# A change to a kernel

A Trainium2 kernel in raw Bass. Each change is traced through the code before it is run; then its result is given, and at the end why.

## The inputs

From the reference program:

~~~python
D_MODEL = 1024
BATCH = 1
SEQ = 256
DEPTH = 2
N_MIXERS = 2
N_SB_LAYERS = (DEPTH + 1) // 2
N_MLA_LAYERS = DEPTH // 2
Q_BLOCK = 128
EPS = 1e-6
SB_HEADS = 16
SB_HEAD_DIM = D_MODEL // SB_HEADS
MLA_HEADS = 16
MLA_Q_LORA = 256
MLA_KV_LORA = 128
MLA_NOPE_DIM = 64
MLA_ROPE_DIM = 32
MLA_V_DIM = 64
ROPE_THETA = 10000.0
D_FF = 2816
FFN_RESIDUAL_WEIGHT = 0.5
N_NORMS_PER_LAYER = 6
N_A_LAYERS = DEPTH // 2
N_B_LAYERS = DEPTH - N_A_LAYERS
M_HEADS = 4
M_DV = D_MODEL // M_HEADS
M_DK = M_DV // 2
M_CHUNK = 64
GATE_CAP = 15.0
M_QK_W = M_HEADS * M_DK
M_V_W = M_HEADS * M_DV
M_IN_COLS = 2 * M_QK_W + 2 * M_V_W + 2 * M_HEADS
M_SPLITS = [M_QK_W, 2 * M_QK_W, 2 * M_QK_W + M_V_W, 2 * M_QK_W + 2 * M_V_W, 2 * M_QK_W + 2 * M_V_W + M_HEADS]
A_HEAD_DIM = 64
A_Q_HEADS = D_MODEL // A_HEAD_DIM
A_KV_HEADS = 4
A_GROUP = A_Q_HEADS // A_KV_HEADS
WINDOW = 128
ROPE_DIM = A_HEAD_DIM // 4
ROPE_THETA_2 = 500000.0
D_FF_2 = 4 * D_MODEL
PLE_DIM = 256
LN_EPS = 1e-5
def setup_inputs(seed=0):
    out = dict(first_inputs(seed))
    for name, value in second_inputs(seed + 1).items():
        if name != "x":
            out[name + "_2"] = value
    return out
def setup_inputs(seed=0):
    import zlib
    import numpy as np
    out = dict(_drawn_inputs(seed))
    spreads = {}
    factors = {'a_b_igate_2': 64.0,
     'a_head_norm_g_2': 36.907,
     'kv_b_2': 8.0,
     'b_b_q_2': 50.167,
     'b_sinks_2': 8.0,
     'b_b_o_2': 4.262,
     'ple_b_gate_2': 8.0}
    for name, (base, spread) in spreads.items():
        noise = np.random.default_rng([zlib.crc32(name.encode()), seed]).standard_normal(out[name].shape)
        drawn = base * np.exp(spread * noise) if base else spread * noise
        out[name] = __import__('jax').numpy.asarray(drawn.astype(out[name].dtype))
    for name, factor in factors.items():
        out[name] = (out[name] * factor).astype(out[name].dtype)
    return out
~~~

## The kernel

This version passes the check below. Parts that the changes do not touch are left out, as marked.

~~~python
from contextlib import ExitStack
import numpy as np
import concourse.bass as bass
from concourse import mybir
F32 = mybir.dt.float32
F32R = mybir.dt.float32r
I32 = mybir.dt.int32
ALU = mybir.AluOpType
ACT = mybir.ActivationFunctionType
AX = mybir.AxisListType
P = 128
S = 256
T = S // P
D = 1024
KD = D // P
BANK = 512
RAW = 2
RING = 4
UNIT = 2048
# ... lines 20 to 26 left out
HEADS = 16
HD = 64
PAIRS = HEADS // 2
QB = 3 * P
NG = 12 * KD + 3
Q_LORA, KV_LORA, ROPE, NOPE = 256, 128, 32, 64
MLA_IN = Q_LORA + KV_LORA + ROPE
MLA_W = NOPE + ROPE
# ... lines 35 to 38 left out
M_DV = 256
# ... lines 40 to 62 left out
def build(nc, a, out):
    ctx = ExitStack()
    with ctx:
# ... lines 66 to 72 left out
        xTh, xTl = xT[:, 0], xT[:, 1]
        raw = sb("weights_raw", [P, RAW, UNIT])
        whi = sb("weights_high", [P, RING, UNIT], F32R)
        wlo = sb("weights_low", [P, RING, UNIT], F32R)
# ... lines 77 to 86 left out
        with nc.sbuf_tensor("work_front", [P, 9216], F32), nc.sbuf_tensor("softplus_halves", [P, 2, 4, QB], F32R) as halves, \
                nc.sbuf_tensor("exact_masks", [P, 4, P], F32R) as sb_masks:
# ... lines 89 to 109 left out
        wk = ctx.enter_context(nc.psum_tensor("wk", [P, 4, BANK], F32))
        landed = [sem(f"unit_landed_{s}") for s in range(RAW + 1)]
        high_ready = sem("unit_high_ready")
# ... lines 113 to 116 left out
        unit_done = sem("unit_done")
# ... lines 118 to 180 left out
        def row_vectors(name, n):
            return {"ffn": lambda: [g[n // 2, 1 + 4 * (n % 2)]], "sb": lambda: [g[0, 3]], "mla": lambda: [g[1, 3]],
                    "mlstm": lambda: [a["a_head_norm_g_2"][0], a["mix_ln_g_2"][0], a["mix_ln_b_2"][0]],
                    "swa": lambda: [a["kv_b_2"], a["b_b_q_2"][0], a["b_b_o_2"][0], a["mix_ln_g_2"][1], a["mix_ln_b_2"][1]],
                    "mlp": lambda: [a["mlp_ln_g_2"][n], a["mlp_ln_b_2"][n]], "ple": lambda: [a["ple_b_gate_2"][n]]}[name]()
        VECTORS = [(v, s, j) for s, name in enumerate(STAGES)
                   for j, v in enumerate(row_vectors(name, STAGES[:s].count(name)))]
        plan, at = [], 0
        for n, name in enumerate(STAGES):
            plan.append((name, at, STAGES[:n].count(name)))
            at += STAGE_UNITS[name]
        TOTAL = at
        spare = work[:, 10240:10240 + UNIT]
        def spare_free(u):
            for name, U, _ in plan:
                if name in ("sb", "mla", "mlstm") and U - 3 <= u < U + STAGE_UNITS[name] + 4:
                    return False
            return True
        raw_at, raw_turn, raw_before = [], [], []
        held = [[] for _ in range(RAW + 1)]
        for u in range(TOTAL):
# ... lines 202 to 205 left out
            raw_at.append(s)
            raw_turn.append(len(held[s]))
        def ring(tensor, u):
            if tensor is raw:
                return raw[:, raw_at[u], :] if raw_at[u] < RAW else spare
            return tensor[:, u % RING, :]
        def slot(tensor, u, k):
            return ring(tensor, u).rearrange("p (k n) -> p k n", k=k)
        NARROW = {}
        for name, U, _ in plan:
            if name == "mla":
                NARROW.update({U: (4, MLA_IN), U + 1: (4, MLA_IN), U + 3: (2, BANK)})
            if name == "mlstm":
                NARROW[U + 4] = (8, 2 * M_HEADS)
        def part(tensor, u):
            if u not in NARROW:
                return ring(tensor, u)
            k, n = NARROW[u]
            return slot(tensor, u, k)[:, :, 0:n]
        def turned_hidden(groups, j):
            return acc[:, 0, BANK:D] if groups == 1 else wk[:, 2 + j, :]
        def joined(b):
            return wk[:, b:b + 2, :].rearrange("p h (c s) -> p h s c", c=2)
# ... lines 229 to 238 left out
        def column_half(c):
            return slice(c * BANK, (c + 1) * BANK)
# ... lines 241 to 253 left out
        mla_q = work[:, 0:3072].rearrange("p (t h w) -> p t h w", t=T, h=HEADS)
        mla_qT = work[0:MLA_W, 3072:7168].rearrange("p (h s) -> p h s", s=S)
        mla_kT = work[0:MLA_W, 7168:11264].rearrange("p (h s) -> p h s", s=S)
# ... lines 257 to 290 left out
        sin1 = trig[:, 0:32].rearrange("p (t n) -> p t n", t=T)
        sin2 = trig[:, 32:48].rearrange("p (t n) -> p t n", t=T)
        cos1 = trig[:, 48:80].rearrange("p (t n) -> p t n", t=T)
        cos2 = trig[:, 80:96].rearrange("p (t n) -> p t n", t=T)
        NMAX, SUMS, RECIP, SINKX, SMALL = range(5)
        ATT = ("rows_kept_v", "roped", "fill_ready", "fill_a", "fill_v", "v_kept", "scores_ready",
               "max_ready", "probs_ready", "probs_turned", "probs_kept", "out_ready", "sum_read")
        mla_s = {n: sem("mla_" + n) for n in ATT + ("in_ready", "q_rows", "v_first", "k_copied", "squares", "c_scaled", "c_read",
                                                    "c_rows", "cq_turned", "k_kept", "ckv_turned", "cq_high", "ckv_high", "cq_kept",
                                                    "ckv_kept")}
        swa_s = {n: sem("swa_" + n) for n in ATT + ("scores_read", "roped_v", "sink_exp")}
# ... lines 302 to 312 left out
        def rope(E, order, rows, sin, cos, n, at, tiles=range(T)):
            heads = rows.shape[2]
            shape = [P, T, heads, n]
            size = T * heads * n
            prods = [work[:, at + j * size:at + (j + 1) * size]
                     .rearrange("p (t h n) -> p t h n", t=T, h=heads) for j in range(4)]
            x1, x2 = rows[:, :, :, 0:n], rows[:, :, :, n:2 * n]
            for t in tiles:
                c = cos[:, t, :].unsqueeze(1).broadcast_to([P, heads, n])
                s_ = sin[:, t, :].unsqueeze(1).broadcast_to([P, heads, n])
                for dst, src, by in ((0, x1, c), (1, x2, s_), (2, x2, c), (3, x1, s_)):
                    last = E.tensor_tensor(prods[dst][:, t], src[:, t], by, ALU.mult)
                    if not (t == tiles[-1] and dst == 3):
                        order.count(last)
            order.link(last)
            for t in tiles:
                last = E.tensor_tensor(x1[:, t], prods[0][:, t], prods[1][:, t], ALU.subtract)
                order.count(last)
                last = E.tensor_tensor(x2[:, t], prods[2][:, t], prods[3][:, t], ALU.add)
                if t < tiles[-1]:
                    order.count(last)
            return last
# ... lines 335 to 340 left out
        def _(sp):
# ... lines 342 to 440 left out
        def _(pool):
# ... lines 442 to 458 left out
            for col, theta, width in ((0, 10000.0, ROPE), (16, 500000.0, ROPE2)):
                for j, f in enumerate(inverse_frequencies(theta, width)):
                    ins = nc.gpsimd.memset(inv_freq[:, col + j:col + j + 1], float(f))
# ... lines 462 to 506 left out
            def vectors(upto):
                while sent[0] < min(upto, len(VECTORS)):
                    n = sent[0]
                    if n >= 3:
                        _, s, j = VECTORS[n - 3]
# ... lines 512 to 531 left out
        def _(pe):
            def wait_unit(u):
                pe.wait_ge(unit_ready, u + 1)
            def product(dst, left, right, first, last):
                (lh, ll), (rh, rl) = left, right
                nc.tensor.matmul(dst, lh, rh, start=first, stop=False)
                nc.tensor.matmul(dst, lh, rl, start=False, stop=False)
                return nc.tensor.matmul(dst, ll, rh, start=False, stop=last)
# ... lines 540 to 571 left out
            def pair_rows(dst, b, t, weights, k0):
                r = slice(t * P, (t + 1) * P)
                wait_turned(b, t, turned_high)
                for k in (2 * b, 2 * b + 1):
                    wh, wl = weights(k - k0)
# ... lines 577 to 584 left out
            def half_up(u, h, bank):
                wh, wl = slot(whi, u, 8), slot(wlo, u, 8)
# ... lines 587 to 595 left out
            def joined_half(u, h, bank):
                wh, wl = slot(whi, u, 8), slot(wlo, u, 8)
# ... lines 598 to 610 left out
            def high_rows(dst, t, weights, pairs, k0):
                r = slice(t * P, (t + 1) * P)
                for b in pairs:
                    wait_turned(b, t, turned_high)
                    for k in (2 * b, 2 * b + 1):
                        wh, wl = weights(k - k0)
# ... lines 617 to 626 left out
            def group_piece(u, j, apart):
                wh, wl = slot(whi, u + j, 8), slot(wlo, u + j, 8)
                return (lambda t: acc[:, t, j * apart:j * apart + GW]), (lambda k: (wh[:, k, :], wl[:, k, :])), range(KD // 2), 0
            def tile_piece(u, j, dst, n):
                wh, wl = slot(whi, u + j, 4), slot(wlo, u + j, 4)
# ... lines 632 to 661 left out
            def open_joint(u, turn_second):
                both = slice(u % RING, u % RING + 2)
                wh = whi[:, both, :].rearrange("p u (k n) -> p k u n", k=8)
                wl = wlo[:, both, :].rearrange("p u (k n) -> p k u n", k=8)
# ... lines 666 to 681 left out
            def down_tile(u, b, t, first, last):
                wh, wl = slot(whi, u, 2), slot(wlo, u, 2)
# ... lines 684 to 709 left out
            def row_tile(u, dst, k0, t, n):
                wh, wl = slot(whi, u, 4), slot(wlo, u, 4)
# ... lines 712 to 758 left out
            def ffn(U, H, turn_second, between):
# ... lines 760 to 771 left out
                for r in range(2, FG):
                    gate, up, _ = ffn_units(U, r)
# ... lines 774 to 812 left out
            def sb_stage(U, turn_second):
                row_product(U, lambda t, c: acc[:, t, c * BANK:(c + 1) * BANK], turn_second=turn_second)
                def group(n, half):
# ... lines 816 to 819 left out
                    wh, wl = slot(whi, U + 4 + n, 8), slot(wlo, U + 4 + n, 8)
# ... lines 821 to 826 left out
                def out_tile(u, c, k0, t):
                    wait_unit(u)
                    wh, wl = slot(whi, u, 4), slot(wlo, u, 4)
# ... lines 830 to 896 left out
                for t in range(T):
                    pe.wait_ge(sbs["out_kept"], PAIRS - 1 + t)
# ... lines 899 to 909 left out
            def attention(name, sm, scores, between, turn_late=None):
                late = name == "swa"
                def turn_probs(h):
                    pe.wait_ge(sm["probs_ready"], h + 1)
                    if h >= 2:
                        pe.wait_ge(sm["probs_kept"], h - 1)
                    for b in range(3):
                        mm = nc.tensor.transpose(wk[:, 2 + h % 2, b * P:(b + 1) * P], raised(name, h)[:, b * P:(b + 1) * P],
                                                 ident[:, :])
                    mm.then_inc(sm["probs_turned"], 1)
                def v(h, t):
                    if late:
                        g = KV_HEADS + head(name, h) // (HEADS // KV_HEADS)
                        return swa_kv[:, t, g * HD:(g + 1) * HD]
                    return mla_v[:, t, h * HD:(h + 1) * HD]
                def values(h):
                    pe.wait_ge(sm["probs_kept"], h + 1)
                    if name == "mla" and h == 0:
                        pe.wait_ge(sm["v_kept"], 2)
                    if late and h == 8:
                        pe.wait_ge(sm["fill_a"], 3)
                        pe.wait_ge(sm["fill_v"], 2)
                    n = head(name, h)
                    c = slice(n * HD, (n + 1) * HD)
                    p = probs_T[:, h % 2, :]
                    nc.tensor.matmul(acc[:, 0, c], p[:, 0:P], v(h, 0), start=True, stop=True)
                    nc.tensor.matmul(acc[:, 1, c], p[:, P:S], v(h, 0), start=True, stop=False)
                    nc.tensor.matmul(acc[:, 1, c], p[:, S:QB], v(h, 1), start=False, stop=True).then_inc(sm["out_ready"], 1)
                scores(0)
                if not late:
                    scores(1)
                between()
                for h in range(HEADS):
                    if late and h % 2 == 0 and h + 2 < HEADS:
                        scores(h // 2 + 1)
                    if not late and h + 2 < HEADS:
                        scores(h + 2)
                    turn_probs(h)
                    if h:
                        values(h - 1)
                    if late and h == 4:
                        turn_late()
                    if h == HEADS - 4:
                        turn_half(name, 0)
                values(HEADS - 1)
            def fill_free(sm, f):
                if f >= 4:
                    kept = (f - 4) // 2 + 1
                    pe.wait_ge(sm["fill_a" if f % 2 == 0 else "fill_v"], kept)
            def mla_stage(U, turn_second):
# ... lines 960 to 974 left out
                def q_tile(u, t, dsts):
                    wait_unit(u)
                    wh, wl = slot(whi, u, 2), slot(wlo, u, 2)
# ... lines 978 to 986 left out
                    for k in range(2):
                        for c, dst in enumerate(dsts):
                            mm = nc.tensor.matmul(dst, xTl[:, k, r], wh[:, k, c * BANK:(c + 1) * BANK], start=False, stop=k == 1)
# ... lines 990 to 1014 left out
                turn_ckv(0)
                turn_cq(1)
                q_rest(0).then_inc(mla_s["q_rows"], 1)
                q_first(1).then_inc(unit_done, 1)
                turn_ckv(1)
                q_rest(1).then_inc(unit_done, 1)
# ... lines 1021 to 1036 stand in the diff
                    wh, wl = slot(whi, u, HEADS), slot(wlo, u, HEADS)
                    r = slice(t * P, (t + 1) * P)
                    for c in range(2):
                        h = slice(8 * c, 8 * c + 8)
                        mm = product(acc[:, t, c * BANK:(c + 1) * BANK], (xTh[:, 2, r], xTl[:, 2, r]),
# ... lines 1042 to 1054 stand in the diff
                def scores(h):
                    s = wk[:, h % 2, :]
                    if h < 2:
                        pe.wait_ge(mla_s["fill_v" if h else "fill_a"], 4)
                    else:
                        pe.wait_ge(mla_s["max_ready"], h - 1)
                    if h == 2:
                        pe.wait_ge(mla_s["fill_a"], 5)
                        pe.wait_ge(mla_s["fill_v"], 5)
                    q, k = mla_qT[:, h, :], mla_kT[:, h, :]
                    nc.tensor.matmul(s[:, 0:P], q[:, 0:P], k[:, 0:P], start=True, stop=True)
                    nc.tensor.matmul(s[:, P:QB], q[:, P:S], k, start=True, stop=True).then_inc(mla_s["scores_ready"], 1)
                attention("mla", mla_s, scores, between)
            def turn_heads(sm, f0, rows, heads, width, shift=0, bank_free=None):
                for j in range(heads // 2):
                    f = f0 + j
                    if bank_free is None:
                        fill_free(sm, f)
                    else:
                        bank_free(f)
                    for e in range(2):
                        for t in range(T):
                            mm = nc.tensor.transpose(wk[0:width, (f + shift) % 4, e * S + t * P:e * S + (t + 1) * P],
                                                     rows[:, t, 2 * j + e, :], ident[:, :])
                    mm.then_inc(sm["fill_ready"], 1)
            def mlstm_stage(U, turn_second, o):
# ... lines 1081 to 1083 left out
                wh, wl = slot(whi, u, 8), slot(wlo, u, 8)
                for k in range(KD):
                    mm = product(wk[0:8, 0, 0:S], (wh[:, k, 0:8], wl[:, k, 0:8]), (xTh[:, k, :], xTl[:, k, :]), k == 0, k == KD - 1)
# ... lines 1087 to 1106 left out
                wh, wl = slot(whi, U + 8, 8), slot(wlo, U + 8, 8)
# ... lines 1108 to 1137 left out
                pe.wait_ge(ml["k_kept"], 2)
# ... lines 1139 to 1151 left out
            def swa_stage(U, turn_second):
# ... lines 1153 to 1155 left out
                pe.wait_ge(swa_s["rows_kept_v"], 1)
# ... lines 1157 to 1160 left out
                pe.wait_ge(swa_s["roped"], 1)
# ... lines 1162 to 1165 left out
                mm.then_inc(swa_s["fill_ready"], 1)
                second_half(0, 1).then_inc(unit_done, 1)
                pe.wait_ge(swa_s["roped_v"], 1)
# ... lines 1169 to 1171 left out
                pe.wait_ge(swa_s["fill_a"], 2)
                pe.wait_ge(swa_s["fill_v"], 1)
                def between():
                    second_half(1, 1).then_inc(unit_done, 1)
                def scores(p):
                    if p:
                        pe.wait_ge(swa_s["max_ready"], 2 * p)
                    if p in (4, 6):
                        pe.wait_ge(swa_s["fill_a" if p == 4 else "fill_v"], 3 if p == 4 else 2)
# ... lines 1181 to 1184 left out
                    for s, q, kk in heads:
                        nc.tensor.matmul(s[:, P:QB], q[:, P:S], kk, start=True, stop=True,
                                         skip_group_check=True).then_inc(swa_s["scores_ready"], 1)
                def turn_late():
                    pe.wait_ge(swa_s["roped"], 2)
                    for b in range(2):
# ... lines 1191 to 1194 left out
                        mm.then_inc(swa_s["fill_ready"], 1)
                attention("swa", swa_s, scores, between, turn_late)
            def ple_stage(U, n, turn_second):
# ... lines 1198 to 1200 left out
                wh, wl = slot(whi, u, 2), slot(wlo, u, 2)
# ... lines 1202 to 1220 left out
            for s, (name, U, n) in enumerate(plan):
# ... lines 1222 to 1243 left out
                if name == "mla":
# ... lines 1245 to 1250 left out
                if name == "swa":
# ... lines 1252 to 1254 left out
                if name in ("mla", "mlstm", "swa"):
# ... lines 1256 to 1258 left out
        def _(act):
            chain = Chain(act, act_chain)
            A = nc.scalar.activation
            next_unit, sums, first_sums, halves = [0], [0], [0], [0]
            def split(u):
                act.wait_ge(landed[raw_at[u]], 16 * raw_turn[u])
                if u >= RING:
                    act.wait_ge(unit_done, u - RING + 1)
                A(part(whi, u), part(raw, u), ACT.Copy).then_inc(high_ready, 1)
            def split_to(u):
# ... lines 1269 to 1274 stand in the diff
                act.wait_ge(squared, sums[0])
                A(stat[:, at + 2:at + 3], stat[:, at:at + 1], ACT.Sqrt, scale=(4.0 if half else 1.0) / D,
                  bias=eps[:, 1:2] if half else eps[:, 0:1]).then_inc(std_ready, 1)
            def square_halves(t, src, waits, at, scale):
                for c in range(2):
                    act.wait_ge(*waits[c])
# ... lines 1281 to 1289 left out
                A(stat[:, at + 2:at + 3], stat[:, at:at + 1], ACT.Sqrt, scale=scale / D,
                  bias=stat[:, 40 + at:41 + at]).then_inc(std_ready, 1)
            def keep_turned(m, gain, t, pairs=range(KD // 2)):
                r = slice(t * P, (t + 1) * P)
                for b in pairs:
                    act.wait_ge(turned, KD * m + 4 * t + b + 1)
                    if gain is None:
                        A(xTh[:, 2 * b:2 * b + 2, r], wk[:, b, t * S:(t + 1) * S].rearrange("p (k s) -> p k s", k=2),
                          ACT.Copy).then_inc(turned_high, 1)
                    else:
                        for k in (2 * b, 2 * b + 1):
                            ins = A(xTh[:, k, r], wk[:, b, t * S + (k % 2) * P:t * S + (k % 2 + 1) * P], ACT.Copy,
                                    scale=gain[:, k:k + 1])
                        ins.then_inc(turned_high, 1)
            def keep_mixed(name, o, pairs):
                for b in pairs:
                    act.wait_ge(mix_turned, KD // 2 * o + b + 1)
                    A(xTh[:, 2 * b:2 * b + 2, :].rearrange("p k s -> p (k s)"), mix_bank(name, b),
                      ACT.Copy).then_inc(mix_high, 1)
            def enter_first(m, gain):
# ... lines 1310 to 1312 left out
                A(slot(whi, 0, 8)[:, 0:4, :], slot(raw, 0, 8)[:, 0:4, :], ACT.Copy).then_inc(first_high, 1)
                act.wait_ge(gains_kept, 1)
                keep_turned(m, gain, 0, range(2))
                act.wait_ge(landed[0], 16)
                A(slot(whi, 0, 8)[:, 4:8, :], slot(raw, 0, 8)[:, 4:8, :], ACT.Copy).then_inc(high_ready, 1)
                next_unit[0] = 1
                keep_turned(m, gain, 0, range(2, KD // 2))
                act.wait_ge(landed[raw_at[1]], 16 * raw_turn[1])
                for c in range(2):
                    k = slice(4 * c, 4 * c + 4)
                    A(slot(whi, 1, 8)[:, k, :], slot(raw, 1, 8)[:, k, :], ACT.Copy).then_inc(high_ready if c else first_high, 1)
# ... lines 1324 to 1345 left out
            def leave_recurrent(norms, U, m):
# ... lines 1347 to 1353 left out
                A(stat[:, 12:13], stat[:, 52:53], ACT.Copy, scale=-1.0 / D).then_inc(var_ready, 1)
                act.wait_ge(var_ready, T * norms + 2)
                chain.link(A(xn[:, 1, :], x[:, 1, :], ACT.Square, bias=stat[:, 12:13], accum_out=stat[:, 53:54]))
                A(stat[:, 3:4], stat[:, 53:54], ACT.Sqrt, scale=1.0 / D, bias=eps[:, 2:3]).then_inc(dev_ready, 1)
# ... lines 1358 to 1380 left out
            def hidden_step(h, back, bank, source, buffer, func, unit, splits, sums):
# ... lines 1382 to 1395 left out
                A(hTh[:, buffer].rearrange("p k s -> p (k s)"), hid[:, buffer, :], ACT.Copy).then_inc(hidden_high, 1)
                split(splits[-1])
            def open_hidden(U, H, F, func, r):
# ... lines 1399 to 1409 left out
                for j in range(r):
                    act.wait_ge(hidden_turned, F + j + 1)
                    A(hTh[:, j].rearrange("p k s -> p (k s)"), turned_hidden(r, j), ACT.Copy).then_inc(hidden_high, 1)
# ... lines 1413 to 1423 left out
            def mlp(U, H, F, n):
# ... lines 1425 to 1433 left out
                A(hTh[:, 1].rearrange("p k s -> p (k s)"), wk[:, 0, :], ACT.Copy).then_inc(ple_s["high"], 1)
            def sb_stage(U):
                def keep_k(j):
                    act.wait_ge(unit_done, U + 6 + 2 * j)
                    A(sb_k[:, 2 * j:2 * j + 2, :].rearrange("p j s -> p (j s)"), sb_rows(2 * j + 1),
                      ACT.Copy).then_inc(sbs["k_kept"], 1)
# ... lines 1440 to 1451 left out
                act.preload_act_table_set("natural_log_exp_and_others")
                split_to(U + 8)
                for p in range(PAIRS + 3):
                    if p < PAIRS:
                        logs(2 * p)
                        logs(2 * p + 1)
                    if 1 <= p <= PAIRS:
# ... lines 1459 to 1464 left out
                    if p >= 2 and p - 2 < PAIRS:
# ... lines 1466 to 1469 left out
            def pair_high(j):
                act.wait_ge(sbs["out_ready"], 2 * j + 2)
                A(sb_out(j)[0], acc[:, j % 2, 0:S], ACT.Copy).then_inc(sbs["out_high"], 1)
            def keep_fills(sm, fills, first, dst, width, shift=0):
                for f in fills:
                    if f % 2 == 0:
                        act.wait_ge(sm["fill_ready"], f - first + 1)
# ... lines 1477 to 1483 stand in the diff
                        act.wait_ge(sm["out_ready"], h - 1)
                    A(probs_T[:, h % 2, :], wk[:, 2 + h % 2, 0:QB], ACT.Copy).then_inc(sm["probs_kept"], 1)
                if sink:
                    act.preload_act_table_set("natural_log_exp_and_others")
                for h in range(HEADS):
                    act.wait_ge(sm["max_ready"], h + 1)
                    for t, c in ((0, slice(0, P)), (1, slice(P, QB))):
                        e, at = raised(name, h)[:, c], 2 * head(name, h) + t
                        ins = A(e, e, ACT.Exp, scale=-1.0, bias=att_stat[:, NMAX, at:at + 1], accum_out=att_stat[:, SUMS, at:at + 1])
# ... lines 1493 to 1498 stand in the diff
                    if h == HEADS - 3:
                        keep_mixed(name, o, range(1))
                    if sink and h in (8, HEADS - 1):
                        c = slice(0, HEADS) if h == 8 else slice(HEADS, 2 * HEADS)
                        act.wait_ge(sm["sum_read"], (h + 1) // 8)
                        A(att_stat[:, SMALL, c], att_stat[:, SINKX, c], ACT.Exp).then_inc(sm["sink_exp"], 1)
                keep_probs(HEADS - 1)
            def mla_stage(U, o):
# ... lines 1507 to 1515 left out
                def keep_cq(t):
                    act.wait_ge(mla_s["cq_turned"], t + 1)
                    for k in range(2):
                        ins = A(xTh[:, k, t * P:(t + 1) * P], wk[:, 0, k * S + t * P:k * S + (t + 1) * P], ACT.Copy,
                                scale=gain_cols[:, 96 + k:97 + k])
                    ins.then_inc(mla_s["cq_high"], 1)
                def keep_ckv(t):
                    act.wait_ge(mla_s["ckv_turned"], t + 1)
                    r = slice(t * P, (t + 1) * P)
                    A(xTh[:, 2, r], wk[:, 1, r], ACT.Copy, scale=gain_cols[:, 98:99]).then_inc(mla_s["ckv_high"], 1)
                squares(0)
# ... lines 1527 to 1532 stand in the diff
                act.wait_ge(mla_s["q_rows"], 1)
                A(work[:, 0:D], acc[:, 0, :], ACT.Copy)
# ... lines 1535 to 1550 stand in the diff
                    act.wait_ge(unit_done, U + 6 + j)
                    A(ml_q[:, 2 * j:2 * j + 2, :].rearrange("p h s -> p (h s)"), wk[:, 1 + j, :], ACT.Copy,
                      scale=M_DK ** -0.5).then_inc(ml["q_kept"], 1)
                def deviation(p):
                    act.wait_ge(ml["var_ready"], p + 1)
                    A(ml_half[:, 4 * p:4 * p + 4], ml_var[:, 4 * p:4 * p + 4], ACT.Sqrt,
# ... lines 1557 to 1564 left out
                act.preload_act_table_set("natural_log_exp_and_others")
# ... lines 1566 to 1577 left out
                act.preload_act_table_set("sqrt_and_others")
                split_to(U + 14)
                deviation(0)
                keep_mixed("mlstm", o, range(2))
                split_to(U + 16)
                deviation(1)
            def swa_stage(U, o):
# ... lines 1585 to 1591 stand in the diff
            act.dma_start(gain_rows[12 * KD:12 * KD + 2, :],
                          a["mla_q_norm"].rearrange("l (k p) -> (l k) p", p=P)).then_inc(gains_loaded, 16)
            act.dma_start(gain_rows[12 * KD + 2:NG, :], a["mla_kv_norm"]).then_inc(gains_loaded, 16)
            act.preload_act_table_set("sqrt_and_others")
            act.wait_ge(eps_ready, 3)
            before = None
            for s, (name, U, n) in enumerate(plan + [(None, TOTAL, 0)]):
                scaled = name in ("ffn", "sb", "mla")
                gain = None
                if scaled:
                    col = {"ffn": (6 * (n // 2) + 4 * (n % 2)), "sb": 2, "mla": 8}[name] * KD
                    gain = gain_cols[:, col:col + KD]
                if before is None:
                    enter_first(m, gain)
                if before in ("ffn", "sb", "mla"):
# ... lines 1607 to 1612 left out
                elif before in ("mlp", "swa"):
                    leave_norm(norms, U, m)
                if before in ("mlstm", "mlp", "swa"):
                    norms += 1
                if before == "ple":
                    leave_ple(plan[s - 1][2], U, m)
# ... lines 1619 to 1641 left out
        def _(dve):
            chain = Chain(dve, dve_chain)
            V = nc.vector
            next_unit = [0]
            def split(u):
                dve.wait_ge(high_ready, u + 1)
                V.tensor_tensor(part(wlo, u), part(raw, u), part(whi, u).bitcast(F32), ALU.subtract).then_inc(unit_ready, 1)
            def split_to(u):
                while next_unit[0] < min(u, TOTAL):
                    split(next_unit[0])
                    next_unit[0] += 1
            def split_half(u, c):
                k = slice(c * UNIT // 2, (c + 1) * UNIT // 2)
                if c == 0:
                    dve.wait_ge(high_ready, u + 1)
                ins = V.tensor_tensor(ring(wlo, u)[:, k], ring(raw, u)[:, k], ring(whi, u)[:, k].bitcast(F32), ALU.subtract)
                if c:
                    ins.then_inc(unit_ready, 1)
                    next_unit[0] = u + 1
            def keep_turned(m, gain, t, pairs=range(KD // 2)):
                r = slice(t * P, (t + 1) * P)
                for b in pairs:
                    dve.wait_ge(turned_high, KD * m + 4 * t + b + 1)
                    if gain is None:
                        V.tensor_tensor(xTl[:, 2 * b:2 * b + 2, r], wk[:, b, t * S:(t + 1) * S].rearrange("p (k s) -> p k s", k=2),
                                        xTh[:, 2 * b:2 * b + 2, r].bitcast(F32), ALU.subtract).then_inc(turned_kept, 1)
                    else:
                        for k in (2 * b, 2 * b + 1):
                            ins = V.scalar_tensor_tensor(xTl[:, k, r], wk[:, b, t * S + (k % 2) * P:t * S + (k % 2 + 1) * P],
                                                         gain[:, k:k + 1], xTh[:, k, r].bitcast(F32),
                                                         ALU.mult, ALU.subtract)
                        ins.then_inc(turned_kept, 1)
# ... lines 1674 to 1683 left out
            def scale_rows(t):
# ... lines 1685 to 1687 left out
                if t == 0:
                    ins = V.tensor_scalar(scales[:, :], ident[:, :], y, None, ALU.mult)
                else:
                    ins = V.tensor_scalar(xn[:, t, :], x[:, t, :], y, None, ALU.mult)
                ins.then_inc(scales_ready, 1)
# ... lines 1693 to 1794 left out
            def ffn(U, H):
                open_hidden(U, H, 1)
                for r in range(1, FG):
                    gate, up, _ = ffn_units(U, r)
# ... lines 1799 to 1833 left out
            def sb_stage(U):
# ... lines 1835 to 1856 left out
                for m, mask in enumerate((neg_tri, neg_ones, ident, later)):
                    ins = V.tensor_copy(sb_masks[:, m, :], mask[:, :])
                ins.then_inc(sbs["masks_kept"], 1)
                split_to(U + 6)
                dve.wait_ge(unit_done, U + 4)
                for t in range(T):
                    ins = V.tensor_copy(sb_v[:, t, :], acc[:, t, :])
                ins.then_inc(sbs["v_kept"], 1)
# ... lines 1865 to 1884 left out
            def keep_fills(sm, fills, first, dst, width, shift=0):
                for f in fills:
                    if f % 2:
                        dve.wait_ge(sm["fill_ready"], f - first + 1)
                        j = f - fills[0]
                        V.tensor_copy(dst[0:width, 2 * j:2 * j + 2, :], wk[0:width, (f + shift) % 4, :].rearrange(
                            "p (e s) -> p e s", e=2)).then_inc(sm["fill_v"], 1)
            def attention(name, o, U, sm, scale, bias, sink, after_two):
                def maxima(h):
                    ring = 4 if sink else 3
                    dve.wait_ge(sm["scores_ready"], h + 1)
                    if h >= ring:
                        dve.wait_ge(sm["probs_turned"], h - ring + 1)
                    e, n = raised(name, h), head(name, h)
                    for t, c in ((0, slice(0, P)), (1, slice(P, QB))):
                        ins = V.tensor_tensor_reduce(e[:, c], wk[:, h % 2, c], bias[:, c], -scale,
                                                     minus_sinks[:, n:n + 1] if sink else HUGE, ALU.add, ALU.min,
                                                     att_stat[:, NMAX, 2 * n + t:2 * n + t + 1])
                    ins.then_inc(sm["max_ready"], 1)
                def sink_terms(c):
                    n = slice(HEADS * c, HEADS * c + HEADS)
                    dve.wait_ge(sm["max_ready"], 8 * c + 8)
                    V.tensor_tensor(att_stat[:, SINKX, n].rearrange("p (h t) -> p h t", t=T),
                                    att_stat[:, NMAX, n].rearrange("p (h t) -> p h t", t=T),
                                    sinks[:, 8 * c:8 * c + 8].unsqueeze(2).broadcast_to([P, 8, T]),
                                    ALU.add).then_inc(sm["sum_read"], 1)
                def outputs(c):
                    dve.wait_ge(sm["out_ready"], 8 * c + 8)
                    n = slice(HEADS * c, HEADS * c + HEADS)
                    if sink:
                        dve.wait_ge(sm["sink_exp"], c + 1)
# ... lines 1916 to 1918 left out
                    for t in range(T):
                        ins = V.tensor_tensor(xn[:, t, c * BANK:(c + 1) * BANK].rearrange("p (h w) -> p h w", w=HD),
                                              acc[:, t, c * BANK:(c + 1) * BANK].rearrange("p (h w) -> p h w", w=HD),
                                              r[:, :, t:t + 1].broadcast_to([P, 8, HD]), ALU.mult)
                        ins.then_inc(mixed, 1)
                for h in range(HEADS):
# ... lines 1925 to 1932 stand in the diff
                    if h in (7, 15) and sink:
                        sink_terms(h // 8)
                    if h == 11:
                        outputs(0)
                keep_mixed(name, o, range(1))
                dve.wait_ge(mix_turned, KD // 2 * o + 2)
                V.tensor_copy(xTh[:, 2:4, :].rearrange("p k s -> p (k s)"), mix_bank(name, 1)).then_inc(mix_high, 1)
# ... lines 1940 to 1942 left out
            def mla_stage(U, outs):
                k_rows = xn[:, :, 3 * P + NOPE:3 * P + MLA_W]
# ... lines 1945 to 1949 left out
                def read_ckv(t):
                    chain.count(V.memset(xn[:, t, 3 * P:3 * P + NOPE], 0.0))
# ... lines 1952 to 1954 left out
                def rotate_ckv(t):
                    dve.wait_ge(dve_chain, chain.n)
                    dve.wait_ge(trig_ready, 1)
                    rope(V, chain, k_rows.unsqueeze(2), sin1, cos1, ROPE // 2, 5632, [t]).then_inc(mla_s["c_rows"], 1)
                def lows_cq(t):
                    r = slice(t * P, (t + 1) * P)
                    dve.wait_ge(mla_s["cq_high"], t + 1)
                    for k in range(2):
                        V.scalar_tensor_tensor(xTl[:, k, r], wk[:, 0, k * S + t * P:k * S + (t + 1) * P],
                                               gain_cols[:, 96 + k:97 + k], xTh[:, k, r].bitcast(F32),
                                               ALU.mult, ALU.subtract).then_inc(mla_s["cq_kept"], 1)
                def lows_ckv(t):
                    r = slice(t * P, (t + 1) * P)
                    dve.wait_ge(mla_s["ckv_high"], t + 1)
                    V.scalar_tensor_tensor(xTl[:, 2, r], wk[:, 1, r], gain_cols[:, 98:99], xTh[:, 2, r].bitcast(F32),
                                           ALU.mult, ALU.subtract).then_inc(mla_s["ckv_kept"], 1)
                    V.tensor_copy(mla_kT[NOPE:MLA_W, 0, r], wk[NOPE:MLA_W, 1, S + t * P:S + (t + 1) * P]).then_inc(mla_s["ckv_kept"], 1)
# ... lines 1972 to 1980 left out
                rotate_ckv(1)
                split_to(U + 5)
                lows_ckv(1)
                dve.wait_ge(unit_done, U + 4)
                V.tensor_copy(work[:, 1536 + D:1536 + D + BANK], wk[:, 3, :]).then_inc(mla_s["fill_v"], 1)
                V.tensor_copy(work[:, 1536:1536 + D], acc[:, 1, :]).then_inc(mla_s["rows_kept_v"], 1)
# ... lines 1987 to 1998 stand in the diff
                split_to(U + 6)
                dve.wait_ge(ml["bias_loaded"], 32)
                dve.wait_ge(unit_done, U + 5)
                V.tensor_scalar(ML_PRE, wk[0:8, 0, 0:S], gate_bias[0:8, 0:1], None, ALU.add).then_inc(ml["biased"], 1)
                dve.wait_ge(ml["tanh"], 1)
                chain.link(V.tensor_scalar(ML_PRE, ML_PRE, GATE_CAP, None, ALU.mult))
# ... lines 2005 to 2028 left out
                def keep_k(j):
                    dve.wait_ge(unit_done, U + 8 + j)
                    V.tensor_copy(ml_k[:, 2 * j:2 * j + 2, :].rearrange("p h s -> p (h s)"),
                                  acc[:, 0, BANK:D] if j else wk[:, 0, :]).then_inc(ml["k_kept"], 1)
                def keep_v(c):
                    dve.wait_ge(unit_done, U + 11 + 2 * c)
                    n = slice(c * BANK, (c + 1) * BANK)
                    for t in range(T):
                        ins = V.tensor_copy(ml_v[:, t, 2 * c:2 * c + 2, 0:M_DV], acc[:, t, n].rearrange("p (h w) -> p h w", w=M_DV))
                    ins.then_inc(ml["v_kept"], 1)
                def normalize(p):
# ... lines 2040 to 2057 left out
                    for j in js:
                        h, t = j // T, j % T
                        c = slice(h * M_DV, (h + 1) * M_DV)
                        ins = V.scalar_tensor_tensor(xn[:, t, c], ml_out(h, t)[:, 0:M_DV], ml_moments[:, h, t, 0:1],
                                                     ml_gate[:, t, c], ALU.subtract, ALU.mult)
                        if (h, t) == (2, 1):
                            ins.then_inc(ml["out_read"], 1)
# ... lines 2065 to 2070 left out
                    for t in range(T):
                        for h in (2 * p, 2 * p + 1):
                            c, j = slice(h * M_DV, (h + 1) * M_DV), T * h + t
                            ins = V.tensor_scalar(xn[:, t, c], xn[:, t, c], ml_scale[:, j:j + 1], None, ALU.mult)
                            ins.then_inc(mixed, 1) if h % 2 else chain.count(ins)
# ... lines 2076 to 2095 left out
            def swa_stage(U, outs, nv):
# ... lines 2097 to 2099 left out
                for t in range(T):
                    ins = V.tensor_tensor(swa_kv[:, t, :], acc[:, t, BANK:D], vec[:, nv % 3, 0:BANK], ALU.add)
                ins.then_inc(swa_s["rows_kept_v"], 1)
# ... lines 2103 to 2105 left out
                def keep_rows(c):
                    dve.wait_ge(unit_done, U + 4 + 2 * c)
                    n = slice(c * BANK, (c + 1) * BANK)
                    for t in range(T):
                        ins = V.tensor_tensor(swa_q[:, t, 8 * c:8 * c + 8, :].rearrange("p (i e) w -> p e i w", e=2),
# ... lines 2111 to 2114 left out
                    ins.then_inc(swa_s["rows_kept_v"], 1)
                keep_rows(0)
                dve.wait_ge(dve_chain, chain.n)
                dve.wait_ge(swa_s["rows_kept_v"], 2)
                dve.wait_ge(trig_ready, 1)
                rope(V, chain, swa_q[:, :, 0:8, 0:ROPE2], sin2, cos2, ROPE2 // 2, 9216).then_inc(swa_s["roped_v"], 1)
# ... lines 2121 to 2298 left out
~~~

## The check

Each version is built for the chip and then run in the instruction-level simulator with its race detector on. The run must end, and the outputs must be finite and agree with the reference within bounds. A version can fail by a data race, a semaphore race, a deadlock, NaN or inf, wrong values, a read of memory that it has not written, or a refusal by the build. The simulator fills memory that was never written with NaN and refuses most reads of bytes that still belong to an earlier tile. The race detector takes semaphore waits and drains, with what follows from them, as order. Queue order serves between TensorE's matmuls and transposes, except in the row-tile case below; on another engine it does not order a compute instruction's write after an earlier compute instruction's read, whatever the distance. It also counts as data races, when nothing orders them, two engines on one PSUM bank and 32-partition quadrant, reads included; two matmuls from different row tiles of one tiling mode into one bank and quadrant; and two Pool instructions in which different Q7 cores both read or both write the same 16 partitions, the cores being counted from each operand's start partition. A wait on an engine's compute instruction covers its earlier compute instructions. Most reads of SBUF or PSUM bytes last written under another tensor's name are refused, padding included.

## Change 1, to the kernel above

~~~diff
--- before.py
+++ after.py
@@ -1021,16 +1021,14 @@
                 pe.wait_ge(mla_s["ckv_kept"], 4)
                 u = U + 4
                 wait_unit(u)
-                wh, wl = whi[:, u % RING, :], wlo[:, u % RING, :]
-                for j in range(PAIRS):
-                    f = 2 + j
-                    if f in (4, 5):
-                        pe.wait_ge(mla_s["fill_a" if f == 4 else "fill_v"], 1)
-                    if f >= 6:
-                        pe.wait_ge(mla_s["k_kept"], f - 5)
-                    for e in range(2):
-                        c = slice((2 * j + e) * P, (2 * j + e + 1) * P)
-                        mm = product(wk[:, (f + 2) % 4, e * S:(e + 1) * S], (wh[:, c], wl[:, c]), (xTh[:, 2, :], xTl[:, 2, :]), True, True)
+                wh, wl = slot(whi, u, HEADS), slot(wlo, u, HEADS)
+                for b in range(4):
+                    if b >= 2:
+                        pe.wait_ge(mla_s["fill_a" if b == 2 else "fill_v"], 1)
+                    for c in range(2):
+                        pair = slice(4 * b + 2 * c, 4 * b + 2 * c + 2)
+                        mm = product(wk[:, b, c * S:(c + 1) * S], (wh[:, pair, 0:NOPE], wl[:, pair, 0:NOPE]),
+                                     (xTh[:, 2, :], xTl[:, 2, :]), True, True)
                     mm.then_inc(mla_s["fill_ready"], 1)
                 pe.wait_ge(mla_s["rows_kept_v"], 1)
                 def v_tile(t):
@@ -1042,13 +1040,14 @@
                                      (wh[:, h, NOPE:P], wl[:, h, NOPE:P]), True, True)
                     return mm
                 v_tile(0).then_inc(mla_s["v_first"], 1)
-                pe.wait_ge(mla_s["roped"], 1)
                 def q_bank_free(f):
-                    if f < 14:
-                        pe.wait_ge(mla_s["k_kept"], f - 5)
+                    if f % 4 == 2:
+                        pe.wait_ge(mla_s["roped"], f // 4)
+                    if f < 10:
+                        pe.wait_ge(mla_s["k_kept"], 2 * (f - 6) + 2)
                     else:
-                        pe.wait_ge(mla_s["fill_a" if f % 2 == 0 else "fill_v"], 2 + (f - 14) // 2)
-                turn_heads(mla_s, 10, mla_q, HEADS, MLA_W, 2, q_bank_free)
+                        pe.wait_ge(mla_s["fill_a" if f % 2 == 0 else "fill_v"], 2 + (f - 10) // 2)
+                turn_heads(mla_s, 6, mla_q, HEADS, MLA_W, 2, q_bank_free)
                 pe.wait_ge(mla_s["k_copied"], 16)
                 def between():
                     v_tile(1).then_inc(unit_done, 1)
@@ -1269,6 +1268,15 @@
                 while next_unit[0] < min(u, TOTAL):
                     split(next_unit[0])
                     next_unit[0] += 1
+            def split_half(u, c):
+                k = slice(c * UNIT // 2, (c + 1) * UNIT // 2)
+                if c == 0:
+                    act.wait_ge(landed[raw_at[u]], 16 * raw_turn[u])
+                    act.wait_ge(unit_done, u - RING + 1)
+                ins = A(ring(whi, u)[:, k], ring(raw, u)[:, k], ACT.Copy)
+                if c:
+                    ins.then_inc(high_ready, 1)
+                    next_unit[0] = u + 1
             def root_mean_square(src, t, at, half=False):
                 sums[0] += 1
                 A(xn[:, t, :], src, ACT.Square, accum_out=stat[:, at:at + 1]).then_inc(squared, 1)
@@ -1477,7 +1485,7 @@
                         j = f - fills[0]
                         A(dst[0:width, 2 * j:2 * j + 2, :], wk[0:width, (f + shift) % 4, :].rearrange(
                             "p (e s) -> p e s", e=2), ACT.Copy).then_inc(sm["fill_a"], 1)
-            def attention(name, o, sm, sink):
+            def attention(name, o, sm, sink, U):
                 def keep_probs(h):
                     act.wait_ge(sm["probs_turned"], h + 1)
                     if h >= 2:
@@ -1493,6 +1501,8 @@
                     ins.then_inc(sm["probs_ready"], 1)
                     if h:
                         keep_probs(h - 1)
+                    if not sink and h in (2, 5):
+                        split_half(U + 6, h // 5)
                     if sink and h == 5:
                         act.wait_ge(sm["fill_ready"], 4)
                         A(swa_qT[:, 4:6, :], acc[:, 0, BANK:D].rearrange("p (e s) -> p e s", e=2), ACT.Copy).then_inc(sm["fill_a"], 1)
@@ -1527,6 +1537,7 @@
                 keep_cq(0)
                 split_to(U + 4)
                 squares(1)
+                act.preload_act_table_set("natural_log_exp_and_others")
                 keep_ckv(0)
                 keep_cq(1)
                 split_to(U + 5)
@@ -1535,16 +1546,16 @@
                 A(work[:, D:D + BANK], wk[:, 2, :], ACT.Copy).then_inc(mla_s["fill_a"], 1)
                 keep_ckv(1)
                 split_to(U + 6)
-                for j in range(PAIRS):
-                    act.wait_ge(mla_s["fill_ready"], j + 1)
-                    A(mla_kT[0:NOPE, 2 * j:2 * j + 2, :], wk[0:NOPE, j % 4, :].rearrange("p (e s) -> p e s", e=2),
-                      ACT.Copy).then_inc(mla_s["k_kept"], 1)
-                act.preload_act_table_set("natural_log_exp_and_others")
+                for b in range(4):
+                    act.wait_ge(mla_s["fill_ready"], b + 1)
+                    for e in range(2):
+                        A(mla_kT[0:NOPE, 4 * b + e:4 * b + e + 3:2, :],
+                          wk[NOPE * e:NOPE * e + NOPE, b, :].rearrange("p (c s) -> p c s", c=2),
+                          ACT.Copy).then_inc(mla_s["k_kept"], 1)
+                keep_fills(mla_s, range(6, 14), 2, mla_qT, MLA_W, 2)
                 act.wait_ge(mla_s["v_first"], 1)
                 A(mla_v[:, 0, :], acc[:, 0, :], ACT.Copy).then_inc(mla_s["v_kept"], 1)
-                keep_fills(mla_s, range(10, 18), 2, mla_qT, MLA_W, 2)
-                split_to(U + 7)
-                attention("mla", o, mla_s, False)
+                attention("mla", o, mla_s, False, U)
                 split_to(U + 9)
             def mlstm_stage(U, o):
                 def keep_q(j):
@@ -1585,7 +1596,7 @@
                 split_to(U + 8)
                 keep_fills(swa_s, range(0, 1), 0, swa_kT, P, 2)
                 keep_fills(swa_s, range(1, 3), 0, swa_qT, P, 2)
-                attention("swa", o, swa_s, True)
+                attention("swa", o, swa_s, True, U)
                 split_to(U + 10)
             m = hidden = norms = opened = outs = 0
             act.dma_start(gain_rows[0:12 * KD, :], g.rearrange("l n (k p) -> (l n k) p", p=P)).then_inc(gains_loaded, 16)
@@ -1925,8 +1936,10 @@
                     maxima(h)
                     if h == 1:
                         after_two()
-                    if not sink and h in (3, 6):
-                        split_half(U + 6, h // 6)
+                    if not sink and h in (2, 4):
+                        split_half(U + 5, h // 4)
+                    if not sink and h in (7, 9):
+                        split_half(U + 6, h // 9)
                     if sink and h == 7:
                         dve.wait_ge(sm["fill_ready"], 5)
                         V.tensor_copy(swa_qT[:, 6:8, :], acc[:, 1, BANK:D].rearrange("p (e s) -> p e s", e=2)).then_inc(sm["fill_v"], 1)
@@ -1987,12 +2000,13 @@
                 dve.wait_ge(mla_s["fill_v"], 1)
                 dve.wait_ge(mla_s["fill_a"], 1)
                 dve.wait_ge(mla_s["rows_kept_v"], 1)
-                rope(V, chain, mla_q[:, :, :, NOPE:MLA_W], sin1, cos1, ROPE // 2, 3072).then_inc(mla_s["roped"], 1)
-                split_to(U + 6)
+                for c in range(2):
+                    rope(V, chain, mla_q[:, :, 8 * c:8 * c + 8, NOPE:MLA_W], sin1, cos1, ROPE // 2,
+                         6144 - 1024 * c).then_inc(mla_s["roped"], 1)
                 def keep_v():
                     dve.wait_ge(unit_done, U + 5)
                     V.tensor_copy(mla_v[:, 1, :], acc[:, 1, :]).then_inc(mla_s["v_kept"], 1)
-                keep_fills(mla_s, range(10, 18), 2, mla_qT, MLA_W, 2)
+                keep_fills(mla_s, range(6, 14), 2, mla_qT, MLA_W, 2)
                 dve.wait_ge(bias_ready, 3)
                 attention("mla", outs, U, mla_s, MLA_W ** -0.5, causal, False, keep_v)
             def mlstm_stage(U, outs):
~~~

### Trace

1. The diff, hunk by hunk.
 - PE K product: 4 banks `wk[:, b]`, two heads per stationary operand, `fill_ready` +4 instead of +8.
 - PE q turns: `f0` 10→6, new `q_bank_free`; the wait on `roped` moves into it.
 - ACT: new `split_half`; `attention` takes `U`; halves of unit U+6 are split at h=2,5.
 - ACT: the exp table preload moves up. K copies go per (b,e). `keep_fills` uses range(6,14), and the mla_v[:,0] copy follows it. `split_to(U+7)` goes.
 - swa passes `U`.
 - DVE attention: U+5 halves at h=2,4 and U+6 halves at 7,9. DVE `split_to(U+6)` goes.
 - DVE rope runs in two halves with scratch at 6144 and 5120, and `roped` reaches 2. `keep_fills` uses range(6,14).

2. K product mapping. `pair = slice(4*b + 2*c, 4*b + 2*c + 2)` with `0:NOPE` gives 2×64 = 128 stationary columns, so `wk[64e:64e+64, b, c*256:...]` holds head 4b+2c+e. ACT reads `wk[NOPE * e:..., b, :]` as (c s) and writes heads `4*b + e:4*b + e + 3:2`. For b=0,e=0 these are 0,2; for b=1,e=1 they are 5,7; for b=3,e=1 the slice 13:16:2 gives 13,15. All sixteen heads are covered once and stay in bounds. Is the operand legal? Each later dimension is an element step inside the partition (step 128, count 2), and the partition dimension is untouched. Output is 256 fp32 in one bank. The copy from partitions 64–127 to 0–63 starts on quadrant boundaries. The printed lines show no other three-dimensional stationary operand, so a builder restriction cannot be excluded, but none is shown.

3. PSUM for K. Each c is a complete three-matmul group in its own 256 columns. The second `start=True` clears bits of the bank, but the first group has finished by then; the Trainium skill's PSUM page says only bits are cleared, never data. Banks 0,1 last held cq and ckv: `pe.wait_ge(mla_s["ckv_kept"], 4)` stands after all DVE lows, which themselves follow ACT's highs. Banks 2,3 held q rows: ACT's `wk[:, 2, :]` copy gives fill_a=1 and DVE's `wk[:, 3, :]` copy gives fill_v=1, and b=2,3 wait on exactly those.

4. ACT copies wait `fill_ready >= b + 1`, so bank b is complete. k_kept rises twice per bank, to 8. q turns: f=6 uses bank (6+2)%4=0 and waits k_kept 2; f=7 bank 1, 4; f=8 bank 2, 6; f=9 bank 3, 8. Each means both halves of its bank were read. f=10 waits fill_a 2+0=2, being 1 plus the copy of f=6; f=11 fill_v 2; f=12 fill_a 3 (f=8); f=13 fill_v 3 (f=9). All match the bank four turns back.

5. `keep_fills(range(6, 14), 2)` waits fill_ready f-1: f=6 needs 5 = four K plus the first turn, and f=13 needs 12, the total. Destination heads 2j with j=f-6 agree with `turn_heads`. Final fill counts are 1+4=5 on both engines. `scores(0)` waits fill_a 4, meaning f=10 has left bank 0; `scores(1)` waits fill_v 4, f=11 and bank 1. `scores(2)` waits for 5 and 5 before `turn_probs(0)` enters bank 2. The constants still fit. K for every head is implied by k_kept 8 at f=9.

6. Rope halves. size = 2·8·16 = 256, so four products take 1024 columns: 6144–7168 for c=0 and 5120–6144 for c=1. mla_qT head h starts at 3072+256h. While c=1 runs, f=6..9 may be copied: heads 0–7, columns 3072–5120. No overlap with either scratch. Heads 8–15 come from f=10..13, and f=10 waits `roped` 10//4=2. Heads 0–7 rows wait roped 6//4=1. PE reading heads 0–7 of mla_q meets c=1 writing heads 8–15 only. mla_kT begins at 7168, just beyond.

7. Does c=1 overwrite the ckv scratch at 5632–5760 while `rotate_ckv(1)`'s final add still reads it? That add carries c_rows, not the chain, so DVE order alone is insufficient. But rope c=0 executes `order.link(last)` after its products, a wait on a later DVE instruction, which covers the earlier add. Inside c=1 the link orders products before adds in the same way. Closed.

8. Removed order around v. `v_tile(0)` overwrites acc[:,0] after fill_a 1, which follows ACT's `A(work[:, 0:D], acc[:, 0, :], ...)`, and after rows_kept_v. ACT now keeps fills before copying acc[:,0]; PE needs nothing from that copy until `values(0)` waits v_kept 2. No cycle. The layout of mla_v is left out.

9. Units on ACT. `split_to(U + 6)` finished U+5. `split_half(U+6)`: h=2 gives 2//5=0, h=5 gives 1. It waits landed and `unit_done >= U+3`, which PE reached before K. high_ready becomes U+7 at h=5 and next_unit U+7. U+6 is absent from NARROW, so the full ring is right.

10. Units on DVE. next_unit is U+5 before attention. h=2→c=0, h=4→c=1: waits high_ready U+6, already given. h=7→c=0, h=9→c=1: waits high_ready U+7, from ACT's h=5. Could that lock? ACT h=5 needs max_ready 6, issued at DVE h=5, before the h=7 wait. The raw slot of U+6 may have to wait for lows; at worst U+5's, done at DVE h=4. That needs scores 5 and probs_turned 2, and PE gets those from ACT work up to h=2, before ACT stalls. In either layout progress continues. The unit_ready order stays U+6, then U+7. U+5's low slot is protected through ACT's unit_done wait, followed by high_ready.

11. The table preload sits after `squares(1)`; the ACT calls printed next are Copies, then Exp. The body of `squares` is left out, but the preload only selects a set. `split_half` for swa is skipped by `not sink`.

12. Weighing: no fault follows from the printed lines. The riskiest new access is rope's scratch inside mla_qT while early heads are being filled; it is closed by `pe.wait_ge(mla_s["roped"], f // 4)` together with the 5120 boundary. Remaining doubt lies in the two-dimensional stationary operand and unseen users of the semaphores. The forecast is a pass.

Verdict before the run: it passes the check (chance of passing: 84 in 100).

### Result

The version was refused by the build.

~~~text
AssertionError: matmul: the stationary operand (lhsT) lowers to [[8192, 128], [128, 2], [1, 64]], which must be a [K, M] pattern with exactly one free dimension (got 3 dims including the partition dim); slice or rearrange lhsT so its free dims merge (the compiler back end: "RHS AP can only have one free dimension")
  line 531, in build: @block.tensor
  line 1244, in _: mla_stage(U, turn_second)
  line 1030, in mla_stage: mm = product(wk[:, b, c * S:(c + 1) * S], (wh[:, pair, 0:NOPE], wl[:, pair, 0:NOPE]),
  line 537, in product: nc.tensor.matmul(dst, lh, rh, start=first, stop=False)
~~~

## Trying a fix

Step 2 of the trace judged this operand legal and left a builder restriction only as a doubt; the message states that restriction. `wh[:, pair, 0:NOPE]` lowers to `[[8192, 128], [128, 2], [1, 64]]`: 8192 is the row of four 2048-column slots, 128 the step between heads, 64 the K columns of one head. The 64 V columns between the two runs keep `[128, 2]` and `[1, 64]` from merging, and `lhsT` may have one free dimension. The change's `pair` line set it off; `wl` has the same slip. A repair can put the K columns of neighbouring heads side by side. Repacking while unit U+4 is split into high and low keeps one 128-column operand per pair. V's moving operand must follow the new layout.

~~~diff
--- before.py
+++ after.py
@@ -223,4 +223,11 @@
             k, n = NARROW[u]
             return slot(tensor, u, k)[:, :, 0:n]
+        HALVED = {U + 4 for name, U, _ in plan if name == "mla"}
+        def packed(tensor, u):
+            if u not in HALVED:
+                return part(tensor, u)
+            if tensor is raw:
+                return ring(tensor, u).rearrange("p (h e w) -> p e h w", h=HEADS, e=2)
+            return ring(tensor, u).rearrange("p (e h w) -> p e h w", e=2, h=HEADS)
         def turned_hidden(groups, j):
             return acc[:, 0, BANK:D] if groups == 1 else wk[:, 2 + j, :]
@@ -1022,21 +1029,21 @@
                 u = U + 4
                 wait_unit(u)
-                wh, wl = slot(whi, u, HEADS), slot(wlo, u, HEADS)
+                wh, wl = whi[:, u % RING, :], wlo[:, u % RING, :]
                 for b in range(4):
                     if b >= 2:
                         pe.wait_ge(mla_s["fill_a" if b == 2 else "fill_v"], 1)
                     for c in range(2):
-                        pair = slice(4 * b + 2 * c, 4 * b + 2 * c + 2)
-                        mm = product(wk[:, b, c * S:(c + 1) * S], (wh[:, pair, 0:NOPE], wl[:, pair, 0:NOPE]),
+                        pair = slice((2 * b + c) * P, (2 * b + c + 1) * P)
+                        mm = product(wk[:, b, c * S:(c + 1) * S], (wh[:, pair], wl[:, pair]),
                                      (xTh[:, 2, :], xTl[:, 2, :]), True, True)
                     mm.then_inc(mla_s["fill_ready"], 1)
                 pe.wait_ge(mla_s["rows_kept_v"], 1)
                 def v_tile(t):
-                    wh, wl = slot(whi, u, HEADS), slot(wlo, u, HEADS)
+                    wh, wl = whi[:, u % RING, :], wlo[:, u % RING, :]
                     r = slice(t * P, (t + 1) * P)
                     for c in range(2):
-                        h = slice(8 * c, 8 * c + 8)
+                        h = slice(D + c * BANK, D + (c + 1) * BANK)
                         mm = product(acc[:, t, c * BANK:(c + 1) * BANK], (xTh[:, 2, r], xTl[:, 2, r]),
-                                     (wh[:, h, NOPE:P], wl[:, h, NOPE:P]), True, True)
+                                     (wh[:, h], wl[:, h]), True, True)
                     return mm
                 v_tile(0).then_inc(mla_s["v_first"], 1)
@@ -1264,5 +1271,5 @@
                 if u >= RING:
                     act.wait_ge(unit_done, u - RING + 1)
-                A(part(whi, u), part(raw, u), ACT.Copy).then_inc(high_ready, 1)
+                A(packed(whi, u), packed(raw, u), ACT.Copy).then_inc(high_ready, 1)
             def split_to(u):
                 while next_unit[0] < min(u, TOTAL):
@@ -1657,5 +1664,5 @@
             def split(u):
                 dve.wait_ge(high_ready, u + 1)
-                V.tensor_tensor(part(wlo, u), part(raw, u), part(whi, u).bitcast(F32), ALU.subtract).then_inc(unit_ready, 1)
+                V.tensor_tensor(packed(wlo, u), packed(raw, u), packed(whi, u).bitcast(F32), ALU.subtract).then_inc(unit_ready, 1)
             def split_to(u):
                 while next_unit[0] < min(u, TOTAL):
~~~

Sixteen heads of 64 K columns now fill columns 0 to 1023 and V fills 1024 to 2047, so each pair is one contiguous run of 128 and each V half one run of 512. Both splits use the same permutation, and no semaphore count moves. The new risk is the three free dimensions of the split's operands; `keep_rows` already gives Vector such a pattern, but no printed activation has one. A left-out reader of unit U+4, or a fault hidden behind the build, is the other doubt. A pass is likely. Chance of passing: 79 in 100.

The patched version passed the check.

The run confirms that the repacked U+4 operand builds and that both splits and `v_tile` agree on the layout; the patched version was not run on a chip. The patch cures the fault. It gives up no part of the change and moves no semaphore count. The doubt about the split's three free dimensions is settled for this build. That no left-out line depends on the old layout of U+4 is shown only as far as the check reaches.

## Why change 1 failed

What decides the case is the builder's rule, given in the refusal itself: the stationary operand may have one free dimension only, so two runs with a gap between them cannot be loaded as one. Before change 1, `wh[:, c]` was 128 contiguous columns of one head, keys and values together, which kept that rule.

On a chip. The build refuses this version, so no program exists and nothing reaches a chip.

The trace in hindsight. Step 2 went wrong. It asked whether the operand is legal and answered with "each later dimension is an element step inside the partition". That is the general operand rule for SBUF; it was assumed to be enough for a stationary operand. The same step noted that the printed lines show no other such operand and still passed on. Step 12 kept that doubt and forecast a pass, which was wrong.

The print gave the warning: the removed lines fed `wh[:, c]`, one run, and the three-dimensional `wh[:, h, NOPE:P]` in `v_tile` is the moving operand, not the stationary one. Setting the run of 64 against the outer step of 128 shows that the dims cannot merge. The refusal itself needed the builder's rule.

Step 7 closed on `order.link(last)` being a wait, though the body of `Chain` is not printed; that close is an inference. The bank and semaphore counts of steps 3 to 6 recount correctly, and the patched version keeps those banks and counts.

To carry over. When a change slices a matmul's stationary operand in a new way, as when it packs several heads into one, write its free dims as step and count and check that they merge into one; a strided two-level pattern used as the moving operand does not show that `lhsT` may have it.
